# One transformer block: three-branch gated attention, gated convolution, and gated feed-forward

A Trainium2 kernel in Tile, and a series of changes to it. Each change is traced through the code, then its result is given.

The kernel processes 512 tokens of width 1024, with most matmul operands split into a high and a low float32r part. A `Stream` object loads weights, the first on `nc.scalar` and the rest on `nc.sync`, into three `raw` slots, splits them on the scalar and vector engines (gpsimd takes the low part of the `c1_` tiles) into tiles, most of them of tag `ring`, and hands them to the matmuls through `W.next`. The start-up, inside `tc.manual_schedule()`, scales `xT`, computes values, keys and the first queries, and writes the position bias through the DRAM tile `vd` into `UR`. The attention loop then scores, turns and accumulates token tiles while `fill` interleaves the compression and convolution matmuls; the output projection and the feed-forward part follow. Semaphores are generated from the tile accesses, and slots of one tag pass from tile to tile in the order of first writes.

## The inputs

The reference program's inputs, by name, type and shape:

~~~text
x: float32 [1, 512, 1024]
norm_mix_pre: float32 [1, 1024]
norm_mix_post: float32 [1, 1024]
norm_ffn_pre: float32 [1, 1024]
norm_ffn_post: float32 [1, 1024]
w_in: float32 [1, 1024, 2840]
pe_cmp_k: float32 [1, 32, 64]
pe_cmp_v: float32 [1, 32, 64]
w_cmp_k1: float32 [1, 2048, 256]
w_cmp_k2: float32 [1, 256, 64]
w_cmp_v1: float32 [1, 2048, 256]
w_cmp_v2: float32 [1, 256, 64]
rel_bias: float32 [8, 32]
conv_mix_w: float32 [1, 3, 512]
w_out: float32 [1, 1024, 1024]
w_ffn_up: float32 [1, 1024, 5632]
ffn_conv_w: float32 [1, 3, 5632]
w_ffn_down: float32 [1, 2816, 1024]
~~~

## The kernel

This version passes the check below.

~~~python
import math
from contextlib import ExitStack, nullcontext
import numpy as np
import concourse.bass as bass
import concourse.tile as tile
from concourse import mybir
from concourse._compat import with_exitstack
from concourse.masks import make_identity
F32 = mybir.dt.float32
F32R = mybir.dt.float32r
AF = mybir.ActivationFunctionType
ALU = mybir.AluOpType
AX = mybir.AxisListType
S = 512
D = 1024
P = 128
NT = S // P
KT = D // P
HD = 64
NH = 8
NG = 2
NB = 32
NCMP = 31
DFF = 2816
NF = DFF // P
EPS = 1e-6
BIG = 1e30
ORDER = ("c0 c1 q2 q3:4 h0 q3:4 h1 g0:2 h2 g0:2 h3 g0:2 h4 g0:2 h5 x0:4 h6 x0:4 h7 s b0 "
         "g1 x1 b1 g2 x2 b2 g3 x3 b3")
LOADS = "g w", "T0 T1 T2 w T3 T4 b T5 w T6 T7 w", "x0 x1 v x2 x3 w"
T_TILES = 20
WARM = 8
def f32(ap):
    return ap.bitcast(F32)
class Stream:
    def __init__(self, tc, nc, raw, ring, items, loads=3, splits=2):
        self.tc, self.nc, self.raw, self.ring, self.items = tc, nc, raw, ring, items
        self.loads, self.splits = loads, splits
        self.raws, self.tiles = [], []
        self.at = 0
        self.queue = nc.sync
        self.early = False
        self.pool_lo = set()
        self.pieces = {}
        self.other = {}
    def _load(self):
        n = len(self.raws)
        src, cols, name = self.items[n][:3]
        t = self.raw.tile([P, 1024], F32, tag="raw", name=f"raw_{name}")
        self.queue.dma_start(t[:, :cols], src)
        self.raws.append(t)
    def _split(self):
        n = len(self.tiles)
        _, cols, name = self.items[n][:3]
        pool, tag, bufs = self.other.get(name, (self.ring, "ring", None))
        t = pool.tile([P, 2, 1024], F32R, tag=tag, bufs=bufs, name=f"w_{name}")
        eng = self.nc.gpsimd if name in self.pool_lo else self.nc.vector
        step = self.pieces.get(name, cols)
        for c in range(0, cols, step):
            cs = slice(c, c + step)
            self.nc.scalar.activation(t[:, 0, cs], self.raws[n][:, cs], AF.Copy)
            eng.tensor_tensor(t[:, 1, cs], self.raws[n][:, cs], f32(t[:, 0, cs]), op=ALU.subtract)
        self.tiles.append(t)
    def ahead(self, splits, loads):
        last = len(self.items)
        while len(self.tiles) < min(self.at + splits, last):
            while len(self.raws) <= len(self.tiles):
                self._load()
            with self.tc.high_priority(30) if self.early else nullcontext():
                self._split()
        while len(self.raws) < min(self.at + loads, last):
            self._load()
    def next(self, ahead=None):
        ahead = self.splits if ahead is None else ahead
        self.ahead(1, 1)
        t = self.tiles[self.at]
        self.at += 1
        self.ahead(ahead, ahead + self.loads)
        return t
@with_exitstack
def block_kernel(ctx: ExitStack, tc: tile.TileContext, a, out):
    nc = tc.nc
    MM = nc.tensor.matmul
    act = nc.scalar.activation
    const = ctx.enter_context(tc.tile_pool(name="const", bufs=1))
    rawp = ctx.enter_context(tc.tile_pool(name="rawp", bufs=3))
    ringp = ctx.enter_context(tc.tile_pool(name="ringp", bufs=4))
    hpool = ctx.enter_context(tc.tile_pool(name="hpool", bufs=1))
    ps = ctx.enter_context(tc.tile_pool(name="ps", bufs=1, space=bass.MemoryType.PSUM))
    dram = ctx.enter_context(tc.tile_pool(name="dram", bufs=1, space=bass.MemoryType.DRAM))
    def bank(tag, bufs, name):
        return ps.tile([P, 512], F32, tag=tag, bufs=bufs, name=name)
    mm_bank = lambda name: bank("mm", 3, name)
    sc_bank = lambda name: bank("sc", 2, name)
    pt_bank = lambda name: bank("pt", 2, name)
    o_bank = lambda name: bank("o", 1, name)
    def split(hi, lo, src):
        act(hi, src, AF.Copy)
        nc.vector.tensor_tensor(lo, src, f32(hi), op=ALU.subtract)
    VK = [0, 2, 5, KT]
    items = [(a["w_v"][:, 280 * VK[n]:280 * VK[n + 1]], 280 * (VK[n + 1] - VK[n]), f"v{n}") for n in range(3)]
    wt = lambda n, name: (a["w_t"][n].rearrange("p k c -> p (k c)"), 1024, name)
    c1 = lambda c: (a["w_c1"][c].rearrange("p l c -> p (l c)"), 1024, f"c1_{c}")
    items += [wt(2, "k0"), wt(3, "k1"), wt(4, "q0"), wt(5, "q1"), wt(0, "c0"), wt(1, "c1")]
    named = {"q2": wt(6, "q2"), "q3": wt(7, "q3")}
    named.update({f"h{c}": c1(c) for c in range(8)})
    named.update({f"{n}{c}": wt(8 + 3 * c + k, f"t{n}{c}") for c in range(4) for k, n in enumerate("gxb")})
    steps = {"s": 1, "q2": 8, "q3": 8, "c0": 8, "c1": 8}
    steps.update({f"h{c}": 2 for c in range(8)})
    steps.update({f"{n}{c}": 8 for c in range(4) for n in "gxb"})
    order = []
    for what in ORDER.split():
        name, _, count = what.partition(":")
        order.append((name, int(count) if count else steps[name]))
    assert {n for n, _ in order} == set(steps) and all(sum(c for n, c in order if n == k) == v for k, v in steps.items())
    done_by = lambda names: max(sum(c for _, c in order[:n + 1]) for n, (k, _) in enumerate(order) if k in names)
    PRE1, PRE2, TOTAL = done_by(["q2", "q3", "c0", "c1"]), done_by(["s"]), sum(steps.values())
    seen = {"c0", "c1"}
    for name, _ in order:
        if name not in seen and name in named:
            items.append(named[name])
            seen.add(name)
    OK = [4, 5, 6, 7, 0, 1, 2, 3]
    items += [(a["w_o"][k * P:(k + 1) * P, :], 1024, f"o{k}") for k in OK]
    UP = [m + h * NF for m in range(NF) for h in range(2)]
    items += [(a["w_u"][m].rearrange("p k c -> p (k c)"), 1024, f"u{m}") for m in UP]
    items += [(a["w_d"][f * P:(f + 1) * P, :], 1024, f"d{f}") for f in range(NF)]
    W = Stream(tc, nc, rawp, ringp, items, loads=0)
    W.pieces["v0"] = 280
    W.pool_lo |= {f"c1_{c}" for c in range(8)}
    def mm3(dst, wh, wl, xh, xl, first, last):
        MM(dst, wh, xh, start=first, stop=False)
        MM(dst, wh, xl, start=False, stop=False)
        MM(dst, wl, xh, start=False, stop=last)
    opool_cm = tc.tile_pool(name="opool", bufs=2)
    opool = opool_cm.__enter__()
    ph1_cm = tc.tile_pool(name="ph1", bufs=1)
    ph1 = ph1_cm.__enter__()
    def r16(name, dt=F32):
        return ph1.tile([P, 4096], dt, tag="r16", bufs=3, name=name)
    def t2(name):
        return ph1.tile([P, 520], F32, tag="t2", bufs=3, name=name)
    startup = tc.manual_schedule()
    startup.__enter__()
    gT = const.tile([P, KT], F32, name="gT")
    xT = r16("xT").rearrange("p (k s) -> p k s", k=KT)
    xt = r16("xt").rearrange("p (t d) -> p t d", t=NT)
    oh = t2("oh")
    relT = const.tile([NB, NH], F32, name="relT")
    zero = ph1.tile([P, S], F32R, tag="pth", bufs=2, name="zero")
    nc.vector.memset(f32(zero), 0.0)
    wu = mm_bank("wu")
    for n in range(WARM):
        MM(wu, zero[:, :P], zero, start=n == 0, stop=n == WARM - 1)
    vec = t2("vec")
    vbig = ph1.tile([NH, P], F32, tag="gz", bufs=1, name="vbig")
    nc.gpsimd.memset(vbig, BIG)
    vd = dram.tile([NH, 640], F32, name="vd")
    def load(what):
        if what == "w":
            W.ahead(0, len(W.raws) + 1)
        elif what == "g":
            nc.scalar.dma_start(gT, a["g_mix_pre"])
        elif what == "b":
            nc.sync.dma_start(oh[:NB, :S], a["onehot"])
            nc.sync.dma_start(relT, a["relT"])
        elif what == "v":
            nc.sync.dma_start(vd[:, P - 1:P - 1 + S], vec[:NH, :S])
            nc.sync.dma_start(vd[:, :P - 1], vbig[:, :P - 1])
        elif what[0] == "T":
            k = int(what[1])
            nc.sync.dma_start(xT[:, k, :], a["xT"][k * P:(k + 1) * P, :])
        else:
            t = int(what[1])
            nc.sync.dma_start(xt[:, t, :], a["x"][t * P:(t + 1) * P, :])
    W.queue = nc.scalar
    for what in LOADS[0].split():
        load(what)
    W.queue = nc.sync
    for what in LOADS[1].split():
        load(what)
    first = const.tile([P, 1], F32, name="first")
    nc.vector.memset(first, 0.0)
    act(first, first, AF.Exp)
    mhalf = const.tile([P, 1], F32, name="mhalf")
    nc.gpsimd.memset(mhalf, -0.5)
    ident = const.tile([P, P], F32, name="ident")
    make_identity(nc, ident)
    zc = [ph1.tile([P, NH, 32], F32, name=f"zc{n}") for n in range(2)]
    bd = ph1.tile([P, 2, 4, P], F32R, name="bd")
    for z in zc:
        nc.gpsimd.memset(z, 0.0)
    nc.gpsimd.memset(f32(bd), 0.0)
    G = const.tile([P, NT, 24], F32, name="G")
    KC = const.tile([P, 2, NG, 32], F32R, name="KC")
    VC = const.tile([P, NG, 2, HD], F32R, name="VC")
    def rstd_of(ss, name):
        r = const.tile([P, 1], F32, tag="rstd", bufs=4, name=name)
        nc.gpsimd.tensor_scalar(r, ss[:, 0:1], ss[:, 1:2], EPS, op0=ALU.add, op1=ALU.add)
        nc.gpsimd.tensor_tensor(r, r, mhalf, op=ALU.pow)
        return r
    def stat(name):
        return const.tile([P, 2], F32, tag="stat", bufs=8, name=name)
    hT = hpool.tile([P, 2, KT, S], F32R, name="hT", tag="hT")
    def transposed(dst, t, src, name):
        for q in range(2):
            tr = pt_bank(f"tr_{name}_{t}_{q}")
            for k in range(4):
                nc.tensor.transpose(tr[:, k * P:(k + 1) * P],
                                    src[:, (4 * q + k) * P:(4 * q + k + 1) * P], ident)
            ks, tok = slice(4 * q, 4 * q + 4), slice(t * P, (t + 1) * P)
            split(dst[:, 0, ks, tok], dst[:, 1, ks, tok], tr.rearrange("p (k c) -> p k c", k=4))
    V2 = ph1.tile([P, NT, 2, NG, 2, HD], F32R, name="V2")
    R = const.tile([P, 2, NT], F32, name="R")
    Rb = ph1.tile([P, S], F32, name="Rb")
    ones = ph1.tile([P, P], F32, tag="ptl", bufs=2, name="ones")
    nc.gpsimd.memset(ones, 1.0)
    pvs = [o_bank("pv0"), sc_bank("pv1"), sc_bank("pv2"), pt_bank("pv3")]
    wv = []
    for k in range(KT):
        act(hT[:, 0, k, :], xT[:, k, :], AF.Copy, scale=gT[:, k:k + 1])
        nc.vector.scalar_tensor_tensor(hT[:, 1, k, :], xT[:, k, :], gT[:, k:k + 1], f32(hT[:, 0, k, :]),
                                       op0=ALU.mult, op1=ALU.subtract)
        if k == 3:
            pb = mm_bank("pb")
            MM(pb[:NH, :], relT, oh[:NB, :S], start=True, stop=True)
        if k == 4:
            act(vec[:NH, :S], pb[:NH, :], AF.Copy, scale=-1.0)
            for what in LOADS[2].split():
                load(what)
        if k == 6:
            W.ahead(1, 1)
        if k in VK:
            wv.append(W.next(0))
        w, kk = wv[-1], k - VK[len(wv) - 1]
        mv = w[:, :, kk * 280:kk * 280 + 280]
        for t in range(NT):
            pv, tok = pvs[t][:, :280], slice(t * P, (t + 1) * P)
            MM(pv, hT[:, 0, k, tok], mv[:, 0], start=k == 0, stop=False)
            MM(pv, hT[:, 1, k, tok], mv[:, 0], start=False, stop=False)
            MM(pv, hT[:, 0, k, tok], mv[:, 1], start=False, stop=k == KT - 1)
    dgs = ph1.tile([P, S], F32, tag="pth", bufs=2, name="dgs")
    def square1(t):
        ss = stat(f"ss_{t}")
        act(xt[:, t, :], xt[:, t, :], AF.Square, scale=1.0 / 32.0, accum_out=ss[:, 0:1])
        nc.gpsimd.tensor_scalar(ss[:, 0:1], ss[:, 0:1], 1.0, EPS, op0=ALU.mult, op1=ALU.add)
        nc.gpsimd.tensor_tensor(R[:, 0, t:t + 1], ss[:, 0:1], mhalf, op=ALU.pow)
        nc.vector.tensor_scalar(dgs[:, t * P:(t + 1) * P], ident, R[:, 0, t:t + 1], None, op0=ALU.mult)
    def proj_steps(p, w, k0=0, k1=KT):
        for k in range(k0, k1):
            c = slice(k * P, (k + 1) * P)
            mm3(p, w[:, 0, c], w[:, 1, c], hT[:, 0, k, :], hT[:, 1, k, :], k == 0, k == KT - 1)
            yield
    def proj(name, ahead=None):
        p = mm_bank(f"pp_{name}")
        for _ in proj_steps(p, W.next(ahead)):
            pass
        return p
    def v_out(t):
        pv = pvs[t]
        r = R[:, 0, t:t + 1]
        src = pv[:, :256].rearrange("p (b d) -> p b d", d=HD)
        v2 = V2[:, t].rearrange("p b g s d -> p (b g) s d")
        act(v2[:, :, 0, :], src, AF.Copy, scale=r)
        nc.vector.scalar_tensor_tensor(v2[:, :, 1, :], src, r, f32(v2[:, :, 0, :]), op0=ALU.mult, op1=ALU.subtract)
        e = const.tile([P, 24], F32, tag="ge", bufs=2, name=f"ge_{t}")
        act(e, pv[:, 256:280], AF.Exp, scale=R[:, 1, t:t + 1])
        nc.vector.tensor_scalar(e, e, 1.0, None, op0=ALU.add)
        nc.vector.reciprocal(G[:, t, :], e)
    convw = const.tile([P, 4, 3], F32, name="convw")
    ffnw = const.tile([P, 2 * NF, 3], F32, name="ffnw")
    peT = const.tile([P, 2, 16], F32, name="peT")
    nc.sync.dma_start(peT, a["pe"])
    nc.sync.dma_start(convw, a["conv_w"])
    nc.sync.dma_start(ffnw, a["ffn_w"])
    for t in range(NT):
        square1(t)
    nc.vector.tensor_scalar(R[:, 1], R[:, 0], -1.0, None, op0=ALU.mult)
    W.ahead(2, 3)
    UR = r16("UR").rearrange("p (h u) -> p h u", h=NH)
    for n in range(2):
        nc.sync.dma_start(UR[:, 4 * n:4 * n + 4, :], bass.AP(tensor=vd.tensor, offset=vd.offset + n * 4 * 640,
                                                             ap=[[1, P], [640, 4], [1, S]]))
    def bias(h, u, n, step=1):
        v = UR[:, h, S - 1 - u]
        return bass.AP(tensor=v.tensor, offset=v.offset, ap=[*v.ap, [-step, n]])
    pk = [proj("k0", 0), mm_bank("pp_k1")]
    prb = mm_bank("prb")
    MM(prb, ones, dgs, start=True, stop=True)
    for t in range(NT):
        v_out(t)
    W.ahead(2, 4)
    act(Rb, prb, AF.Copy)
    for _ in proj_steps(pk[1], W.next(0)):
        pass
    rmask = const.tile([P, 1], F32, name="rmask")
    nc.gpsimd.memset(rmask, 1.0)
    nc.gpsimd.memset(rmask[:NCMP], 0.0)
    def normed(p, name):
        t = t2(name)[:, :S]
        nc.vector.tensor_tensor(t, p, Rb, op=ALU.mult)
        return t
    KK = r16("KK", F32R).rearrange("p (g s j b c) -> p g s j b c", g=NG, s=2, j=NT, b=2)
    def keys(b):
        t = normed(pk[b], f"kt{b}")
        for g in range(NG):
            own = slice(g * HD, (g + 1) * HD)
            oth = slice((1 - g) * HD, (2 - g) * HD)
            src = t[own, :].rearrange("p (j c) -> p j c", j=NT)
            split(KK[own, g, 0, :, b, :], KK[own, g, 1, :, b, :], src)
            nc.sync.dma_start(f32(KK[oth, g, :, :, b, :]), f32(KK[own, g, :, :, b, :]))
    keys(0)
    W.ahead(2, 4)
    Q2 = r16("Q2", F32R).rearrange("p (h t) -> p h t", h=NH)
    def queries(qa, p):
        p = normed(p, f"qt{qa}")
        for e in range(2):
            own = slice(e * HD, (e + 1) * HD)
            oth = slice((1 - e) * HD, (2 - e) * HD)
            h = 2 * qa + e
            act(Q2[own, h, :], p[own, :], AF.Copy, scale=-0.125)
            nc.vector.scalar_tensor_tensor(Q2[oth, h, :], p[own, :], -0.125, f32(Q2[own, h, :]),
                                           op0=ALU.mult, op1=ALU.subtract)
    pq0 = proj("q0", 0)
    keys(1)
    W.ahead(2, 4)
    pq1 = proj("q1", 0)
    queries(0, pq0)
    W.ahead(2, 4)
    queries(1, pq1)
    W.loads = 3
    startup.__exit__(None, None, None)
    X = opool.tile([P, 16, 2, 2, NG, 32], F32R, tag="o16", name="X")
    nc.vector.memset(f32(X[:, :, :, :, :, NCMP:]), 0.0)
    def blocks(kv, p):
        p = normed(p, f"ct{kv}")
        for lh in range(2):
            x32 = ph1.tile([P, 8, NG, 32], F32, tag="t2", bufs=3, name=f"x32_{kv}_{lh}")
            for lp in range(2):
                for g in range(NG):
                    src = p[g * HD:(g + 1) * HD, :]
                    v = bass.AP(tensor=src.tensor, offset=src.offset + lp + 16 * lh,
                                ap=[src.ap[0], [2, 8], [16, NCMP]])
                    pev = peT[lp * HD:(lp + 1) * HD, kv, lh * 8:lh * 8 + 8]
                    nc.vector.tensor_tensor(
                        x32[lp * HD:(lp + 1) * HD, :, g, :NCMP], v,
                        pev[:, :, None].to_broadcast([HD, 8, NCMP]), op=ALU.add)
            ls = slice(lh * 8, lh * 8 + 8)
            split(X[:, ls, kv, 0, :, :NCMP], X[:, ls, kv, 1, :, :NCMP], x32[:, :, :, :NCMP])
    phs = {}
    def hidden_steps(c):
        if c == 0:
            phs[0] = mm_bank("ph")
        w = W.next()
        for l in range(2):
            l2 = 2 * c + l
            for kv in range(2):
                xs = X[:, l2, kv].rearrange("p s g n -> p (s g n)")
                for s in range(2):
                    cc = slice(l * 512 + kv * 256, l * 512 + kv * 256 + 256)
                    MM(phs[0][:, kv * 256:kv * 256 + 256], xs, w[:, s, cc],
                       start=l2 == 0 and kv == 0 and s == 0, stop=l2 == 15 and kv == 1 and s == 1)
            yield
    def second_layer():
        w2 = ph1.tile([P, 2, 2, HD], F32, tag="gz", bufs=1, name="w2")
        nc.sync.dma_start(w2, a["w_c2"])
        ph = phs[0]
        g1 = t2("g1")
        act(g1[:HD, :S], ph[HD:, :], AF.Copy)
        nc.vector.tensor_tensor(g1[:HD, :S], ph[:HD, :], g1[:HD, :S], op=ALU.add)
        act(g1[:HD, :S], g1[:HD, :S], AF.Gelu_apprx_tanh)
        pg = pt_bank("pg")
        for n in range(4):
            nc.tensor.transpose(pg[:, n * HD:(n + 1) * HD], g1[:HD, n * P:(n + 1) * P], ident[:HD, :HD])
        GT = ph1.tile([P, 2, HD], F32, tag="t2", bufs=3, name="GT")
        GV = ph1.tile([P, 2, NG, 4, 32], F32, tag="t2", bufs=3, name="GV")
        pgv = pg[:, :256].rearrange("p (v f c) -> p v f c", v=2, f=2)
        nc.vector.tensor_copy(GT, pgv[:, 0])
        for g in range(NG):
            nc.vector.tensor_copy(GV[:, :, g], pgv[:, 1, :, None, 32 * g:32 * g + 32].to_broadcast([P, 2, 4, 32]))
        pc = pt_bank("pc")
        for hf in range(2):
            MM(pc[:HD, :HD], w2[:, hf, 0, :], GT[:, hf, :], start=hf == 0, stop=hf == 1)
        split(KC[:HD, 0], KC[:HD, 1], pc[:HD, :HD].rearrange("p (g n) -> p g n", g=NG))
        nc.sync.dma_start(f32(KC[HD:]), f32(KC[:HD]))
        for g in range(NG):
            pvc = pt_bank(f"pvc{g}")
            for hf in range(2):
                MM(pvc[:, :HD], GV[:, hf, g].rearrange("p r n -> p (r n)"), w2[:, hf, 1, :],
                   start=hf == 0, stop=hf == 1)
            split(VC[:, g, 0, :], VC[:, g, 1, :], pvc[:, :HD])
    def c_steps(kv):
        p = mm_bank(f"pp_c{kv}")
        yield from proj_steps(p, W.next())
        blocks(kv, p)
    def q_steps(qa):
        p = mm_bank(f"pp_q{qa}")
        yield from proj_steps(p, W.next())
        queries(qa, p)
    def s_steps():
        second_layer()
        yield
    oTc = opool.tile([P, 2, 4, S], F32R, tag="o16", name="oTc")
    oTn = opool.tile([P, 2, 4, S], F32R, tag="o16", name="oTn")
    cz, ct = {}, {}
    def g_steps(c):
        p = mm_bank(f"pcg{c}")
        yield from proj_steps(p, W.next())
        z = cz[c] = t2(f"cz{c}")
        nc.vector.tensor_tensor(z[:, 2:S + 2], p, Rb, op=ALU.mult)
        nc.gpsimd.memset(z[:, :2], 0.0)
    def x_steps(c):
        p = mm_bank(f"pxt{c}")
        yield from proj_steps(p, W.next())
        z = cz[c]
        nc.vector.tensor_tensor(z[:, 2:S + 2], p, z[:, 2:S + 2], op=ALU.mult)
        nc.gpsimd.tensor_tensor(z[:, 2:S + 2], z[:, 2:S + 2], Rb, op=ALU.mult)
        t = ct[c] = t2(f"ct{c}")[:, :S]
        nc.gpsimd.tensor_scalar(t, z[:, 2:S + 2], convw[:, c, 2:3], 1.0, op0=ALU.mult, op1=ALU.mult)
        for tap in (1, 0):
            nc.vector.scalar_tensor_tensor(t, z[:, tap:S + tap], convw[:, c, tap:tap + 1], t,
                                           op0=ALU.mult, op1=ALU.add)
        nc.gpsimd.tensor_tensor(t, t, Rb, op=ALU.mult)
    def b_steps(c):
        p = mm_bank(f"pbg{c}")
        yield from proj_steps(p, W.next())
        nc.vector.tensor_tensor(ct[c], p, ct[c], op=ALU.mult)
        split(oTc[:, 0, c, :], oTc[:, 1, c, :], ct[c])
    kinds = {"q": q_steps, "h": hidden_steps, "g": g_steps, "x": x_steps, "b": b_steps}
    def work():
        live = {}
        for name, count in order:
            if name not in live:
                live[name] = (c_steps(int(name[1])) if name in ("c0", "c1") else s_steps() if name == "s"
                              else kinds[name[0]](int(name[1:])))
            left[name] = left.get(name, steps[name]) - count
            for _ in range(count):
                next(live[name])
                yield
            if not left[name]:
                next(live[name], None)
    left = {}
    filler = work()
    def fill(n):
        for _ in range(n):
            next(filler, None)
    zs, pcs = {}, {}
    def compressed_scores(i):
        pcs[i] = sc_bank(f"pcs{i}")
        pcv = pcs[i].rearrange("p (h s n) -> p h s n", h=NH, s=2)
        for h in range(NH):
            MM(pcv[:, h], Q2[:, h, i * P:(i + 1) * P], KC[:, :, h // 4, :],
               start=True, stop=True)
    def compressed_softmax(i):
        nv = 8 * i + 7
        z = zs[i] = zc[i % 2]
        if i < 2:
            nc.gpsimd.memset(z[:, :, nv:], 0.0)
        pcv = pcs[i].rearrange("p (h s n) -> p h s n", h=NH, s=2)
        zv = z[:, :, :nv]
        u0 = 384 - P * i + 31
        uv = bias(slice(None), u0, nv, 16)
        nc.vector.tensor_tensor(zv, pcv[:, :, 0, :nv], uv, op=ALU.add)
        nc.vector.tensor_tensor(zv, pcv[:, :, 1, :nv], zv, op=ALU.add)
        m = const.tile([P, NH], F32, tag="cm", bufs=2, name=f"cm{i}")
        nc.vector.tensor_reduce(m, zv, axis=AX.X, op=ALU.min)
        nc.vector.tensor_tensor(zv, zv, m[:, :, None].to_broadcast([P, NH, nv]), op=ALU.subtract)
        act(zv, zv, AF.Exp, scale=-1.0)
        sm = const.tile([P, NH], F32, tag="csm", bufs=2, name=f"csm{i}")
        nc.vector.tensor_reduce(sm, zv, axis=AX.X, op=ALU.add)
        nc.vector.reciprocal(sm, sm)
        gv = G[:, i, :].rearrange("p (h b) -> p h b", b=3)[:, :, 0]
        nc.vector.tensor_tensor(sm, sm, gv, op=ALU.mult)
        if i == 0:
            nc.vector.tensor_scalar(sm, sm, rmask, None, op0=ALU.mult)
        nc.vector.tensor_tensor(zv, zv, sm[:, :, None].to_broadcast([P, NH, nv]), op=ALU.mult)
    class Part:
        def __init__(self, i, g, bs):
            self.i, self.g, self.bs, self.n = i, g, bs, f"{i}{g}{bs[0]}"
            self.p, self.nk = {}, P * (i + 1)
            nb = len(bs)
            self.sums = const.tile([P, 4, nb], F32, tag=f"sums{nb}", bufs=2, name=f"sums{self.n}")
            self.mins = const.tile([P, 4, nb], F32, tag=f"mins{nb}", bufs=2, name=f"mins{self.n}")
        def score(self, r):
            i, g, nk = self.i, self.g, self.nk
            h = 4 * g + r
            q = Q2[:, h, i * P:(i + 1) * P]
            sc = sc_bank(f"sc{self.n}{r}")
            p = self.p[r] = ph1.tile([P, S], F32, tag="P", bufs=8, name=f"P{self.n}{r}")
            n = nk * len(self.bs)
            for s in range(2):
                k = KK[:, g, s, :i + 1, self.bs[0], :] if i else KK[:, g, s, 0].rearrange("p b c -> p (b c)")
                MM(sc[:, :n], q, k, start=s == 0, stop=s == 1)
            for b in range(len(self.bs)):
                v = p[:, b * nk:(b + 1) * nk]
                m = self.mins[:, r, b:b + 1]
                nc.vector.tensor_tensor_reduce(v, sc[:, b * nk:(b + 1) * nk], bias(h, 384 - P * i, nk), 1.0, 3e38,
                                               ALU.add, ALU.min, m)
                act(v, v, AF.Exp, bias=m, scale=-1.0, accum_out=self.sums[:, r, b:b + 1])
        def scale(self, r0=0, r1=4):
            i, g, nk, bs = self.i, self.g, self.nk, self.bs
            sums = self.sums[:, r0:r1]
            nc.vector.reciprocal(sums, sums)
            gv = G[:, i, 12 * g:12 * g + 12].rearrange("p (r b) -> p r b", b=3)
            nc.vector.tensor_tensor(sums, sums, gv[:, r0:r1, 1 + bs[0]:2 + bs[-1]], op=ALU.mult)
            for r in range(r0, r1):
                for b in range(len(bs)):
                    v = self.p[r][:, b * nk:(b + 1) * nk]
                    if r == 0:
                        nc.gpsimd.tensor_scalar(v, v, self.sums[:, r, b:b + 1], 1.0, op0=ALU.mult, op1=ALU.mult)
                    else:
                        act(v, v, AF.Copy, scale=self.sums[:, r, b:b + 1])
        def chunks(self):
            return [(b, j) for b in range(len(self.bs)) for j in range(self.i + 1)]
        def turn(self, b, j):
            tr = pt_bank(f"tr{self.n}{b}{j}")
            c0 = b * self.nk + j * P
            for r in range(4):
                nc.tensor.transpose(tr[:, r * P:(r + 1) * P], self.p[r][:, c0:c0 + P], ident)
            pth = ph1.tile([P, S], F32R, tag="pth", bufs=2, name=f"pth{self.n}{b}{j}")
            ptl = ph1.tile([P, S], F32R, tag="ptl", bufs=2, name=f"ptl{self.n}{b}{j}")
            split(pth, ptl, tr)
            return pth, ptl
        def pv(self, o, b, j, pt, first):
            v = V2[:, j, self.bs[b], self.g].rearrange("p s d -> p (s d)")
            MM(o, v, pt[0], start=first, stop=False)
            MM(o, v, pt[1], start=False, stop=False)
    def compressed_turn(i, g):
        tr = pt_bank(f"trc{i}{g}")
        nc.tensor.transpose(tr[:, :P], zs[i][:, 4 * g:4 * g + 4, :].rearrange("p r n -> p (r n)"), ident)
        if i == 0:
            for r in range(4):
                rows = slice(32 * r, 32 * r + 32)
                split(bd[rows, 0, r, :], bd[rows, 1, r, :], tr[rows, :P])
            return
        zt = ph1.tile([P, 2, P], F32R, tag="gz", bufs=1, name=f"zt{i}{g}")
        split(zt[:, 0, :], zt[:, 1, :], tr[:, :P])
        for r in range(4):
            rows = slice(32 * r, 32 * r + 32)
            nc.sync.dma_start(f32(bd[rows, :, r, :]), f32(zt[rows]))
    def compressed_pv(o, g):
        vc = VC[:, g].rearrange("p s d -> p (s d)")
        for s in range(2):
            MM(o, vc, bd[:, s].rearrange("p r c -> p (r c)"), start=False, stop=s == 1)
    def finish(o, i, g):
        tok = slice(i * P, (i + 1) * P)
        t = t2(f"olo{i}{g}")
        act(t[:HD, :S], o[HD:, :], AF.Copy)
        ov = o[:HD, :].rearrange("p (k e c) -> p k e c", e=2, c=P)
        tv = t[:HD, :S].rearrange("p (k e c) -> p k e c", e=2, c=P)
        f = ph1.tile([P, 2, P], F32, tag="gz", bufs=1, name=f"fin{i}{g}")
        for e in range(2):
            nc.vector.tensor_tensor(f[e * HD:(e + 1) * HD], ov[:, :, e, :], tv[:, :, e, :], op=ALU.add)
        split(oTn[:, 0, 2 * g:2 * g + 2, tok], oTn[:, 1, 2 * g:2 * g + 2, tok], f)
    parts = []
    for i in range(NT - 1, -1, -1):
        for g in range(NG):
            parts += [(i, g, (0, 1))] if i == 0 else [(i, g, (0,)), (i, g, (1,))]
    nsteps = len(parts)
    W.early = True
    cur = Part(*parts[0])
    for r in range(4):
        cur.score(r)
        if r % 2:
            cur.scale(r - 1, r + 1)
    o = None
    done = 0
    for n, (i, g, bs) in enumerate(parts):
        nxt = Part(*parts[n + 1]) if n + 1 < nsteps else None
        first, last = bs[0] == 0, bs[-1] == 1
        if n < 2:
            want = (PRE1, PRE2)[n]
        else:
            want = PRE2 + int((TOTAL - PRE2) * ((n - 1) / (nsteps - 2)) ** 1.3)
        inner = int((want - done) * 0.6) if n != 1 else 0
        fill(want - done - inner)
        done = want
        if n == 1:
            compressed_scores(i)
            compressed_softmax(i)
        if first:
            o = o_bank(f"o{i}{g}")
        if last and g == 1 and i:
            compressed_scores(i - 1)
            compressed_softmax(i - 1)
        todo = cur.chunks()
        pend = None
        for m in range(max(4, len(todo))):
            share = inner * (m + 1) // 4 - inner * m // 4 if m < 4 else 0
            if nxt and m < 4:
                nxt.score(m)
                fill(share // 2)
                share -= share // 2
                if m % 2:
                    nxt.scale(m - 1, m + 1)
            pt = None
            if m < len(todo):
                pt = cur.turn(*todo[m])
                if m == 0 and (first if n > 1 else last):
                    compressed_turn(i, g)
            fill(share)
            if pend:
                cur.pv(o, *pend, first and pend[:2] == todo[0])
            pend = (*todo[m], pt) if pt else None
        if pend:
            cur.pv(o, *pend, first and pend[:2] == todo[0])
        if last:
            compressed_pv(o, g)
            finish(o, i, g)
        cur = nxt
    fill(1000)
    ph1_cm.__exit__(None, None, None)
    late = ctx.enter_context(tc.tile_pool(name="late", bufs=1, reuse_waits="tile", side="right"))
    x1 = late.tile([P, NT, D], F32, name="x1")
    h2T = hpool.tile([P, 2, KT, S], F32R, tag="hT", name="h2T")
    LAST_O, LAST = 5, 3
    def token_major(w_tiles, ys, acts, on_half, on_tile, order):
        for t in range(NT):
            for hf in range(2):
                for w, k in zip(w_tiles, order):
                    one(ys[t, hf], acts, w, k, t, hf, False, k == order[-1])
                on_half(t, hf)
            on_tile(t)
    def one(y, acts, w, k, t, hf, first, last):
        oh_, ol_ = acts(k, t)
        cs = slice(hf * 512, (hf + 1) * 512)
        MM(y, oh_, w[:, 0, cs], start=first, stop=False)
        MM(y, ol_, w[:, 0, cs], start=False, stop=False)
        MM(y, oh_, w[:, 1, cs], start=False, stop=last)
    with tc.tile_pool(name="ph2", bufs=1, reuse_waits="tile") as ph2:
        g1t = ph2.tile([P, D], F32, name="g1t")
        g2t = ph2.tile([P, D], F32, name="g2t")
        nc.sync.dma_start(g1t, a["g_mix_post"].broadcast_to([P, D]))
        nc.sync.dma_start(g2t, a["g_ffn_pre"].broadcast_to([P, D]))
        nc.sync.dma_start(x1, a["x"].rearrange("(t p) d -> p t d", p=P))
        for k in OK[-LAST_O:]:
            W.other[f"o{k}"] = (ph2, "wl", LAST_O)
        def oacts(k, t):
            o_ = oTn if k < 4 else oTc
            tok = slice(t * P, (t + 1) * P)
            return o_[:, 0, k % 4, tok], o_[:, 1, k % 4, tok]
        banks = {(0, 0): pt_bank, (0, 1): pt_bank, (1, 0): mm_bank, (1, 1): mm_bank,
                 (2, 0): mm_bank, (2, 1): o_bank, (3, 0): sc_bank, (3, 1): sc_bank}
        sweep = [(1, 0), (1, 1), (2, 0), (3, 0), (3, 1), (0, 0), (0, 1), (2, 1)]
        ys = {th: banks[th](f"y{th[0]}{th[1]}") for th in sweep}
        for n, k in enumerate(OK[:-LAST_O]):
            w = W.next()
            for th in sweep:
                one(ys[th], oacts, w, k, *th, n == 0, False)
        ssq, tts = {}, {}
        def half_done(t, hf):
            if hf == 0:
                ssq[t] = stat(f"ssy{t}")
                tts[t] = ph2.tile([P, D], F32, tag="tt", bufs=3, name=f"tt{t}")
            cs = slice(hf * 512, (hf + 1) * 512)
            junk = ph2.tile([P, S], F32, tag="junk", bufs=2, name=f"jk{t}{hf}")
            act(junk, ys[t, hf], AF.Square, scale=1.0 / 32.0, accum_out=ssq[t][:, hf:hf + 1])
            nc.vector.tensor_tensor(tts[t][:, cs], ys[t, hf], g1t[:, cs], op=ALU.mult)
            if hf == 0 and t >= 2:
                transposed(h2T, t - 2, tts[t - 2], "h2")
        def tile_done(t):
            r = rstd_of(ssq[t], f"rsy{t}")
            s2 = stat(f"ss2_{t}")
            for hf in range(2):
                cs = slice(hf * 512, (hf + 1) * 512)
                nc.vector.scalar_tensor_tensor(x1[:, t, cs], tts[t][:, cs], r, x1[:, t, cs],
                                               op0=ALU.mult, op1=ALU.add)
                act(tts[t][:, cs], x1[:, t, cs], AF.Square, scale=1.0 / 32.0, accum_out=s2[:, hf:hf + 1])
            r = rstd_of(s2, f"rs2_{t}")
            nc.vector.scalar_tensor_tensor(tts[t], x1[:, t, :], r, g2t, op0=ALU.mult, op1=ALU.mult)
        W.ahead(LAST_O + 2, LAST_O + 3)
        wl = [W.next(2) for _ in range(LAST_O)]
        token_major(wl, ys, oacts, half_done, tile_done, OK[-LAST_O:])
        def up_mm(pu, w, cols):
            for k in range(KT):
                c = slice(k * P, (k + 1) * P)
                mm3(pu[:, cols], w[:, 0, c], w[:, 1, c], h2T[:, 0, k, cols], h2T[:, 1, k, cols],
                    k == 0, k == KT - 1)
        early = []
        W.ahead(3, 6)
        for n in range(4):
            w = W.next(max(3 - n, 1))
            pu = (mm_bank if n < 3 else o_bank)(f"pu{n}")
            up_mm(pu, w, slice(0, 256))
            early.append((w, pu))
            if n in (1, 2):
                transposed(h2T, n + 1, tts[n + 1], "h2")
        for w, pu in early:
            up_mm(pu, w, slice(256, 512))
    opool_cm.__exit__(None, None, None)
    ph3 = ctx.enter_context(tc.tile_pool(name="ph3", bufs=1, reuse_waits="tile"))
    aT = ph3.tile([P, NF, 2, S], F32R, name="aT")
    def cv(name):
        return ph3.tile([P, S], F32, tag="cv", bufs=6, name=name)
    def up_conv(m, pu):
        t = cv(f"cv{m}")
        act(t, pu, AF.Copy, scale=ffnw[:, m, 2:3])
        nc.vector.scalar_tensor_tensor(t[:, 1:], pu[:, :S - 1], ffnw[:, m, 1:2], t[:, 1:], op0=ALU.mult, op1=ALU.add)
        nc.vector.scalar_tensor_tensor(t[:, 2:], pu[:, :S - 2], ffnw[:, m, 0:1], t[:, 2:], op0=ALU.mult, op1=ALU.add)
        return t
    ts = {}
    for n, m in enumerate(UP):
        if n < len(early):
            pu = early[n][1]
        else:
            w = W.next()
            pu = mm_bank(f"pu{n}")
            up_mm(pu, w, slice(0, S))
        ts[m] = up_conv(m, pu)
        if m >= NF:
            f = m - NF
            tg, tu = ts[f], ts[m]
            act(tg, tg, AF.Gelu_apprx_tanh)
            nc.vector.tensor_tensor(tg, tg, tu, op=ALU.mult)
            split(aT[:, f, 0, :], aT[:, f, 1, :], tg)
    def dacts(f, t):
        tok = slice(t * P, (t + 1) * P)
        return aT[:, f, 0, tok], aT[:, f, 1, tok]
    banks = {(0, 0): pt_bank, (0, 1): pt_bank, (1, 0): o_bank, (1, 1): sc_bank,
             (2, 0): sc_bank, (2, 1): mm_bank, (3, 0): mm_bank, (3, 1): mm_bank}
    ys = {th: banks[th](f"z{th[0]}{th[1]}") for th in banks}
    for f in range(NF - LAST):
        w = W.next()
        for th in banks:
            one(ys[th], dacts, w, f, *th, f == 0, False)
    gpo = ph3.tile([P, D], F32, name="gpo")
    nc.sync.dma_start(gpo, a["g_ffn_post"].broadcast_to([P, D]))
    fin = {}
    def half_done(t, hf):
        if hf == 0:
            fin[t] = stat(f"ssz{t}")
        junk, tt = cv(f"jz{t}{hf}"), cv(f"tz{t}{hf}")
        act(junk, ys[t, hf], AF.Square, scale=1.0 / 32.0, accum_out=fin[t][:, hf:hf + 1])
        nc.vector.tensor_tensor(tt, ys[t, hf], gpo[:, hf * 512:(hf + 1) * 512], op=ALU.mult)
        fin[t, hf] = tt
    def tile_done(t):
        r = rstd_of(fin[t], f"rsz{t}")
        for hf in range(2):
            cs = slice(hf * 512, (hf + 1) * 512)
            nc.vector.scalar_tensor_tensor(fin[t, hf], fin[t, hf], r, x1[:, t, cs], op0=ALU.mult, op1=ALU.add)
            nc.sync.dma_start(out[t * P:(t + 1) * P, cs], fin[t, hf])
    wl = [W.next(1) for _ in range(LAST)]
    token_major(wl, ys, dacts, half_done, tile_done, list(range(NF - LAST, NF)))
def _bucket_onehot():
    d = np.arange(S)
    df = np.maximum(d, 1).astype(np.float32)
    large = 16 + (np.log(df / np.float32(16)) / np.float32(math.log(8.0)) * np.float32(16)).astype(np.int32)
    bucket = np.where(d < 16, d, np.minimum(large, NB - 1))
    m = np.zeros((NB, S), np.float32)
    m[bucket, d] = 1.0
    return m
def _layout(i):
    w = i["w_in"][0]
    def cols(c0, n=P):
        return w[:, c0:c0 + n].reshape(KT, P, n).transpose(1, 0, 2)
    order = [512, 640, 768, 1024] + [P * q for q in range(4)]
    for c in range(4):
        order += [1816 + P * c, 2328 + P * c, 1304 + P * c]
    w_v = np.concatenate([cols(896), cols(1152, 152)], axis=2).reshape(P, KT * 280)
    c1 = np.stack([i["w_cmp_k1"][0].reshape(16, P, 256), i["w_cmp_v1"][0].reshape(16, P, 256)], axis=2)
    c2 = np.stack([i["w_cmp_k2"][0].reshape(2, P, HD), i["w_cmp_v2"][0].reshape(2, P, HD)], axis=2)
    pe = np.stack([i["pe_cmp_k"][0].reshape(16, P).T, i["pe_cmp_v"][0].reshape(16, P).T], axis=1)
    arrays = {
        "x": i["x"][0],
        "xT": i["x"][0].T,
        "g_mix_pre": i["norm_mix_pre"][0].reshape(KT, P).T, "g_mix_post": i["norm_mix_post"],
        "g_ffn_pre": i["norm_ffn_pre"], "g_ffn_post": i["norm_ffn_post"],
        "w_t": np.stack([cols(c) for c in order]),
        "w_v": w_v,
        "w_c1": c1.reshape(8, 2, P, 512).transpose(0, 2, 1, 3),
        "w_c2": c2.transpose(1, 0, 2, 3),
        "pe": pe,
        "relT": i["rel_bias"].T,
        "onehot": _bucket_onehot(),
        "conv_w": i["conv_mix_w"][0].reshape(3, 4, P).transpose(2, 1, 0),
        "ffn_w": i["ffn_conv_w"][0].reshape(3, 2 * NF, P).transpose(2, 1, 0),
        "w_o": i["w_out"][0],
        "w_u": i["w_ffn_up"][0].reshape(KT, P, 2 * NF, P).transpose(2, 1, 0, 3),
        "w_d": i["w_ffn_down"][0],
    }
    return {k: np.ascontiguousarray(v) for k, v in arrays.items()}
def kernel(**inputs):
    import concourse.bacc as bacc
    from concourse.bass_utils import run_bass_kernel_spmd
    arrays = _layout({k: np.asarray(v) for k, v in inputs.items()})
    nc = bacc.Bacc("TRN2", target_bir_lowering=False, num_devices=1)
    a = {k: nc.dram_tensor(f"in_{k}", v.shape, mybir.dt.from_np(v.dtype), kind="ExternalInput").ap()
         for k, v in arrays.items()}
    out = nc.dram_tensor("out_0", (S, D), F32, kind="ExternalOutput").ap()
    with tile.TileContext(nc) as tc:
        block_kernel(tc, a, out)
    r = run_bass_kernel_spmd(nc, [{f"in_{k}": v for k, v in arrays.items()}], core_ids=[0])
    return r.results[0]["out_0"].reshape(1, S, D)
~~~

## The check

Each version is built for the chip and then run in the instruction-level simulator with its race detector on. The run must end, and the outputs must be finite and agree with the reference within bounds. A version can fail by a data race (a PSUM bank conflict among them), a semaphore race, a deadlock, NaN or inf, wrong values, a read of memory that it has not written, or a refusal by the build. The simulator fills memory that was never written with NaN and refuses most reads of bytes that still belong to an earlier tile. Tile gives a tile its slot at its first write; tiles of one tag take their slots in the order in which the code first writes them, while other ready work may be reordered; a deadlock over slots is found when the kernel is built.

## Change 1, to the kernel above

~~~diff
--- before.py
+++ after.py
@@ -27,7 +27,7 @@
 BIG = 1e30
 ORDER = ("c0 c1 q2 q3:4 h0 q3:4 h1 g0:2 h2 g0:2 h3 g0:2 h4 g0:2 h5 x0:4 h6 x0:4 h7 s b0 "
          "g1 x1 b1 g2 x2 b2 g3 x3 b3")
-LOADS = "g w", "T0 T1 T2 w T3 T4 b T5 w T6 T7 w", "x0 x1 v x2 x3 w"
+LOADS = "g w", "T0 T1 T2 w T3 T4 b T5 w T6 T7 w", "x0 x1 v x2 x3 w w"
 T_TILES = 20
 WARM = 8
 def f32(ap):
~~~

The change appends a second "w" to the last string of LOADS, so W.ahead is called once more at k == 4 and more weight loads enter the nc.sync queue there. Two things are to be checked: whether the first writes of UR and KK can still proceed in r16 order, and whether each added load gets its raw slot from a split that needs nothing queued behind that load.

`r16` has bufs=3 and is first written in the order `xT`, `xt`, `UR`, `KK`. `UR` is written by `nc.sync.dma_start` calls after the `k` loop, `KK` by the scalar copies in `keys(0)`. This code stands inside `tc.manual_schedule()`, which by its name leaves each engine the written order. So `KK` waits for `UR`, and `UR` waits for every load ahead of it on `nc.sync`.

At `k == 4`, `self.at` is 2 and four raws exist. The first "w" calls `W.ahead(0, 5)` and loads up to 7: k1, q0, q1. The added one calls `W.ahead(0, 8)` and loads up to 10: c0, c1, q2. With three `raw` slots, each load needs the split of the item three places earlier. c0 follows k1's split and c1 follows q0's, both written before `keys(0)`. q2 needs q1's split, which is in the `W.ahead(2, 4)` after `keys(0)`.

The Trainium skill, "DMA: Bandwidth & Descriptors", places a DMA's wait on the issuing sequencer. So q2 holds `nc.sync` while q1, c0 and c1 hold the slots; `UR` stands behind q2, `KK` behind `UR`, and q1's split behind `KK` on the scalar engine. The circle is closed.

Verdict: it deadlocks.

Result: the version deadlocked.

~~~text
DeadlockException: Deadlock detected!
Tile raw_q2_233 (needed by I-234, InstDMACopy from kernel.py::50) is waiting for a slot of tag 'raw' of pool 'rawp' (bufs=3); all of that tag's slots are held by raw_c0_229, raw_c1_231, raw_q1_227.
If the tiles on a line above must be live at the same time, raise bufs= for their tag or give some of them another tag.
  line 790, in kernel: with tile.TileContext(nc) as tc:
~~~

## Change 2, to the kernel above

~~~diff
--- before.py
+++ after.py
@@ -173,15 +173,8 @@
         else:
             t = int(what[1])
             nc.sync.dma_start(xt[:, t, :], a["x"][t * P:(t + 1) * P, :])
-    W.queue = nc.scalar
     for what in LOADS[0].split():
         load(what)
-    W.queue = nc.sync
-    for what in LOADS[1].split():
-        load(what)
-    first = const.tile([P, 1], F32, name="first")
-    nc.vector.memset(first, 0.0)
-    act(first, first, AF.Exp)
     mhalf = const.tile([P, 1], F32, name="mhalf")
     nc.gpsimd.memset(mhalf, -0.5)
     ident = const.tile([P, P], F32, name="ident")
@@ -221,12 +214,12 @@
         act(hT[:, 0, k, :], xT[:, k, :], AF.Copy, scale=gT[:, k:k + 1])
         nc.vector.scalar_tensor_tensor(hT[:, 1, k, :], xT[:, k, :], gT[:, k:k + 1], f32(hT[:, 0, k, :]),
                                        op0=ALU.mult, op1=ALU.subtract)
-        if k == 3:
+        if k == 1:
             pb = mm_bank("pb")
             MM(pb[:NH, :], relT, oh[:NB, :S], start=True, stop=True)
-        if k == 4:
+        if k == 3:
             act(vec[:NH, :S], pb[:NH, :], AF.Copy, scale=-1.0)
-            for what in LOADS[2].split():
+            for what in LOADS[1].split():
                 load(what)
         if k == 6:
             W.ahead(1, 1)
@@ -240,6 +233,8 @@
             MM(pv, hT[:, 1, k, tok], mv[:, 0], start=False, stop=False)
             MM(pv, hT[:, 0, k, tok], mv[:, 1], start=False, stop=k == KT - 1)
     dgs = ph1.tile([P, S], F32, tag="pth", bufs=2, name="dgs")
+    for what in LOADS[2].split():
+        load(what)
     def square1(t):
         ss = stat(f"ss_{t}")
         act(xt[:, t, :], xt[:, t, :], AF.Square, scale=1.0 / 32.0, accum_out=ss[:, 0:1])
~~~

The change drops the early pass over LOADS[1] and the warm-up Exp, runs LOADS[1] at k == 3 and LOADS[2] after the loop, and forms pb at k == 1. Two things are to be checked: whether xT[:, k, :], oh and relT are loaded before the instructions that read them, and whether every "w" load gets its raw slot from a split that can run before it.

The copy `act(hT[:, 0, k, :], xT[:, k, :], ...)` opens every iteration, but T0 to T7 are now loaded inside `if k == 3`, after that iteration's copy. For `k` from 0 to 3 it reads bytes that nothing has written. `pb` at `k == 1` likewise reads `oh` and `relT`, which "b" loads at `k == 3`. That fault would appear in the simulator as a read of memory that the kernel has not written; a slot deadlock is met first, because the build finds it.

At `k == 3`, `self.at` is 2 and two raws exist. The three "w" load up to 5, 8 and 11: first v2, k0, k1; then q0, q1, c0; then c1, q2, q3. The second group stands between T5 and T6 on `nc.sync`. v2's split at `k == 5` lets q0 in, so k0, k1 and q0 hold the three `raw` slots.

q1 needs k0's split, at `if k == 6`. Ahead of it on the scalar engine is the copy of `xT[:, 6, :]`, which needs T6, and T6 is queued behind q1. The circle is closed. "v", queued behind q1 as well, never reads `vbig`, so `w2` cannot get the one `gz` slot.

Verdict: it deadlocks.

Result: the version deadlocked.

~~~text
DeadlockException: Deadlock detected!
Tile w2_961 (needed by I-962, InstDMACopy from kernel.py::361) is waiting for a slot of tag 'gz' of pool 'ph1' (bufs=1); all of that tag's slots are held by vbig_97.
Tile raw_q1_202 (needed by I-203, InstDMACopy from kernel.py::50) is waiting for a slot of tag 'raw' of pool 'rawp' (bufs=3); all of that tag's slots are held by raw_k0_191, raw_k1_193, raw_q0_200.
If the tiles on a line above must be live at the same time, raise bufs= for their tag or give some of them another tag.
  line 785, in kernel: with tile.TileContext(nc) as tc:
~~~

## Change 3, to the kernel above

~~~diff
--- before.py
+++ after.py
@@ -114,8 +114,8 @@
         order.append((name, int(count) if count else steps[name]))
     assert {n for n, _ in order} == set(steps) and all(sum(c for n, c in order if n == k) == v for k, v in steps.items())
     done_by = lambda names: max(sum(c for _, c in order[:n + 1]) for n, (k, _) in enumerate(order) if k in names)
-    PRE1, PRE2, TOTAL = done_by(["q2", "q3", "c0", "c1"]), done_by(["s"]), sum(steps.values())
-    seen = {"c0", "c1"}
+    PRE1, PRE2, TOTAL = done_by(["q2", "q3", "c1"]), done_by(["s"]), sum(steps.values())
+    seen = {"c1"}
     for name, _ in order:
         if name not in seen and name in named:
             items.append(named[name])
@@ -125,7 +125,7 @@
     UP = [m + h * NF for m in range(NF) for h in range(2)]
     items += [(a["w_u"][m].rearrange("p k c -> p (k c)"), 1024, f"u{m}") for m in UP]
     items += [(a["w_d"][f * P:(f + 1) * P, :], 1024, f"d{f}") for f in range(NF)]
-    W = Stream(tc, nc, rawp, ringp, items, loads=0)
+    W = Stream(tc, nc, rawp, ringp, items)
     W.pieces["v0"] = 280
     W.pool_lo |= {f"c1_{c}" for c in range(8)}
     def mm3(dst, wh, wl, xh, xl, first, last):
@@ -142,6 +142,9 @@
         return ph1.tile([P, 520], F32, tag="t2", bufs=3, name=name)
     startup = tc.manual_schedule()
     startup.__enter__()
+    first = const.tile([P, 1], F32, name="first")
+    nc.vector.memset(first, 0.0)
+    act(first, first, AF.Exp)
     gT = const.tile([P, KT], F32, name="gT")
     xT = r16("xT").rearrange("p (k s) -> p k s", k=KT)
     xt = r16("xt").rearrange("p (t d) -> p t d", t=NT)
~~~

The change gives W its default loads of 3 from the start, removes c0 from seen and the PRE1 list, and adds a warm-up Exp on first ahead of the loads. Two things are to be checked: whether items still lists every weight once in the order W.next takes them, and whether the loads issued at k == 4 get raw slots from splits that do not depend on later nc.sync transfers.

`items` names c0 and c1 by hand after q1. The loop over `order` appends only names found in `named`, which holds q2, q3 and the h, g, x and b tiles. c0 is no key there, so its absence from `seen` appends nothing and `W.next` meets the same sequence. In `done_by`, c0 ends at 8 steps and the second `q3:4` at 34, so `PRE1` stays 34. The later `first` is still in the code; it takes the slot again once the added Exp is done.

With `loads` at 3, `W.next(0)` at `k == 2` loads up to 5, giving k1 the slot of v1. At `k == 4` the "w" calls `W.ahead(0, 6)` and loads up to 8: q0, q1, c0. These need the splits of v2 (`k == 5`), k0 (`k == 6`) and k1 (`W.ahead(2, 3)`).

The scalar work ahead of those splits reads `first`, PSUM, gT, raws, `xT` and `xt`; T7, x3 and k1 all precede q0 on `nc.sync`. c1 is issued only after `keys(0)` and q2 after `keys(1)`, so both stand behind `UR`. `UR` and then `KK` are written, and every load gets its slot.

Verdict: it passes the check.

Result: the version passed the check.

## Change 4, to the kernel above

~~~diff
--- before.py
+++ after.py
@@ -27,7 +27,7 @@
 BIG = 1e30
 ORDER = ("c0 c1 q2 q3:4 h0 q3:4 h1 g0:2 h2 g0:2 h3 g0:2 h4 g0:2 h5 x0:4 h6 x0:4 h7 s b0 "
          "g1 x1 b1 g2 x2 b2 g3 x3 b3")
-LOADS = "g w", "T0 T1 T2 w T3 T4 b T5 w T6 T7 w", "x0 x1 v x2 x3 w"
+LOADS = "g w", "T0 T1 T2 w T3 T4 b T5 w T6 T7 w", "x0 x1 v x2 x3 w w"
 T_TILES = 20
 WARM = 8
 def f32(ap):
@@ -321,13 +321,16 @@
             act(Q2[own, h, :], p[own, :], AF.Copy, scale=-0.125)
             nc.vector.scalar_tensor_tensor(Q2[oth, h, :], p[own, :], -0.125, f32(Q2[own, h, :]),
                                            op0=ALU.mult, op1=ALU.subtract)
-    pq0 = proj("q0", 0)
+    pq = [mm_bank("pp_q0"), mm_bank("pp_q1")]
+    for _ in proj_steps(pq[0], W.next(0)):
+        pass
     keys(1)
     W.ahead(2, 4)
-    pq1 = proj("q1", 0)
-    queries(0, pq0)
+    for _ in proj_steps(pq[1], W.next(0)):
+        pass
+    queries(0, pq[0])
     W.ahead(2, 4)
-    queries(1, pq1)
+    queries(1, pq[1])
     W.loads = 3
     startup.__exit__(None, None, None)
     X = opool.tile([P, 16, 2, 2, NG, 32], F32R, tag="o16", name="X")
~~~

The change adds a second "w" to the last string of LOADS and creates the pp_q0 and pp_q1 banks together before their projections. Two things are to be checked: whether pp_q0 and pp_q1 take their mm slots only after the earlier mm tiles are released, and whether the loads queued at k == 4 can get raw slots without waiting on work that needs UR, queued behind them.

`mm` has bufs=3, and its tiles are first written in the order `wu`, `pb`, `pp_k0`, `prb`, `pp_k1`, `pp_q0`, `pp_q1`. `mm_bank` takes no slot by itself; the first matmul does, and the two projections still run q0 before q1. `prb` and `pp_k1` follow `wu` and `pb`. The last readers of `prb` and `pp_k0`, `act(Rb, prb, AF.Copy)` and `normed` in `keys(0)`, are written before both projections. The `mm` slots form no circle.

At `k == 4`, `self.at` is 2 with four raws. The first "w" raises the count to 7 and the second, `W.ahead(0, 8)`, to 10, so c0, c1 and q2 are queued on `nc.sync` before `UR`. c0 takes k1's slot and c1 takes q0's, both split before `keys(0)`. q2 needs q1's slot while q1, c0 and c1 fill all three.

q1 is split by the `W.ahead(2, 4)` after `keys(0)`. On the scalar engine that split follows the first write of `KK`. `KK` comes after `UR` in tag `r16`, and the DMA that first writes `UR` is queued behind q2. Each step waits for the next, and none can start.

Verdict: it deadlocks.

Result: the version deadlocked.

~~~text
DeadlockException: Deadlock detected!
Tile raw_q2_233 (needed by I-234, InstDMACopy from kernel.py::50) is waiting for a slot of tag 'raw' of pool 'rawp' (bufs=3); all of that tag's slots are held by raw_c0_229, raw_c1_231, raw_q1_227.
If the tiles on a line above must be live at the same time, raise bufs= for their tag or give some of them another tag.
  line 793, in kernel: with tile.TileContext(nc) as tc:
~~~

## Change 5, to the kernel above

~~~diff
--- before.py
+++ after.py
@@ -156,17 +156,22 @@
     vbig = ph1.tile([NH, P], F32, tag="gz", bufs=1, name="vbig")
     nc.gpsimd.memset(vbig, BIG)
     vd = dram.tile([NH, 640], F32, name="vd")
+    vrows = [dram.tile([P, 4 * 640], F32, name=f"vrows{n}") for n in range(2)]
     def load(what):
         if what == "w":
             W.ahead(0, len(W.raws) + 1)
         elif what == "g":
-            nc.scalar.dma_start(gT, a["g_mix_pre"])
+            nc.sync.dma_start(gT, a["g_mix_pre"])
         elif what == "b":
             nc.sync.dma_start(oh[:NB, :S], a["onehot"])
             nc.sync.dma_start(relT, a["relT"])
         elif what == "v":
-            nc.sync.dma_start(vd[:, P - 1:P - 1 + S], vec[:NH, :S])
-            nc.sync.dma_start(vd[:, :P - 1], vbig[:, :P - 1])
+            nc.sync.dma_start(vd[:, :S], vec[:NH, :S])
+            nc.sync.dma_start(vd[:, S:], vbig)
+        elif what[0] == "s":
+            n = int(what[1])
+            nc.sync.dma_start(vrows[n], bass.AP(tensor=vd.tensor, offset=vd.offset + n * 4 * 640,
+                                                ap=[[0, P], [1, 4 * 640]]))
         elif what[0] == "T":
             k = int(what[1])
             nc.sync.dma_start(xT[:, k, :], a["xT"][k * P:(k + 1) * P, :])
~~~

The change stores vec at the start of each vd row with vbig after it, moves the gT load to nc.sync, and adds vrows tiles with an "s" load branch. Two things are to be checked: whether gT is complete before the first activation scaled by it, and whether the vd offsets read through UR and bias match where vec and vbig now lie.

gT is loaded by one DMA, now on `nc.sync` ahead of T0. The activations with `scale=gT[:, k:k + 1]` read that same tile, so they wait for the DMA's completion whichever queue issued it. This place holds. No string of `LOADS` contains an "s" entry, so the new branch never runs and `vrows` is never written.

The `UR` load gives `UR[p, h, u]` = `vd[h, p + u]`. `bias(h, 384 - P * i, nk)` starts at column 511 - 384 + 128i = 127 + 128i and steps by -1. Query t = 128i + p and key j therefore read `vd[h, 127 + t - j]`. The value for distance d has to lie at 127 + d, with `BIG` at 0 to 126 for the future keys.

The diff puts `vec` at 0 to 511 and `BIG` at 512 to 639. Distances -127 to -1 now read ordinary values, distances 0 to 384 read the value for d + 127, and those from 385 up are masked. Token 0 reads `vd` 127 down to 0, all of it `vec`, so it attends to 128 keys where only key 0 is allowed. Every index read is written, so the output is finite but wrong from the first row.

Verdict: it gives wrong values.

Result: the version gave wrong values.

~~~text
output 0 (1, 512, 1024): relative error 1.244e-01 (under 2e-2 is asked for); farthest at (0, 0, 664): -1.2095856666564941 for 3.179708957672119
~~~
